# Semaphore counts in the expert loop: credits issued before the loop, waits raised to match, and debugging leftovers removed

A Trainium2 kernel in raw Bass, reviewed for correctness before it was run.

## The reference

~~~python
import math
import jax, jax.numpy as jnp
from jax import lax
import numpy as np
D_MODEL = 1024
BATCH = 1
SEQ = 1024
DEPTH = 1
GRID_W = 64
CTX_LEN = 256
EPS = 1e-6
MLA_HEADS = 8
MLA_Q_RANK = 256
MLA_KV_RANK = 128
MLA_NOPE = 64
MLA_ROPE = 32
MLA_V = 64
MLA_SCALE = (MLA_NOPE + MLA_ROPE) ** -0.5
ROPE_BASE = 10000.0
Q_BLOCK = 128
DN_HEADS = 4
DN_DK = 128
DN_DV = 128
DN_QKV = 2 * DN_HEADS * DN_DK + DN_HEADS * DN_DV
CONV_W = 5
CHUNK = 64
N_GROUPS = 4
EXPERTS_PER_GROUP = 8
N_EXPERTS = N_GROUPS * EXPERTS_PER_GROUP
TOP_K = 2
EXPERT_FF = 512
MOE_BLOCK = 128
MIX_WIDTH = MLA_HEADS * MLA_V + DN_HEADS * DN_DV
IN_SPLITS = (MLA_Q_RANK, MLA_KV_RANK, MLA_ROPE, DN_QKV, DN_HEADS * DN_DV, 2 * DN_HEADS, 2 * DN_HEADS)
IN_WIDTH = 2480
kernel_name = "hybrid_mla_gdn_hmoe_diffusion_block"
def rmsnorm(x, gain):
    xf = x.astype(jnp.float32)
    y = xf * lax.rsqrt(jnp.mean(xf * xf, axis=-1, keepdims=True) + EPS)
    return (y * gain.astype(jnp.float32)).astype(x.dtype)
def l2norm(t):
    tf = t.astype(jnp.float32)
    return tf * lax.rsqrt(jnp.sum(tf * tf, axis=-1, keepdims=True) + EPS)
def split_cols(t, sizes):
    return jnp.split(t, np.cumsum(sizes)[:-1].tolist(), axis=-1)
def axial_rope_angles(rows):
    row = jnp.repeat(jnp.arange(rows, dtype=jnp.float32), GRID_W)
    col = jnp.tile(jnp.arange(GRID_W, dtype=jnp.float32), rows)
    half = MLA_ROPE // 2
    inv_freq = ROPE_BASE ** (-jnp.arange(0, half, 2, dtype=jnp.float32) / half)
    ang = jnp.concatenate([row[:, None] * inv_freq, col[:, None] * inv_freq], axis=-1)
    return jnp.cos(ang), jnp.sin(ang)
def apply_rope(x, cos, sin):
    xp = x.astype(jnp.float32).reshape(*x.shape[:-1], MLA_ROPE // 2, 2)
    x0, x1 = xp[..., 0], xp[..., 1]
    out = jnp.stack([x0 * cos - x1 * sin, x0 * sin + x1 * cos], axis=-1)
    return out.reshape(x.shape).astype(x.dtype)
def mla_project(q_lat, kv_lat, k_rope, p):
    B, L, _ = q_lat.shape
    q = (rmsnorm(q_lat, p["mla_q_norm"]) @ p["w_q_up"]).reshape(B, L, MLA_HEADS, MLA_NOPE + MLA_ROPE)
    kv = (rmsnorm(kv_lat, p["mla_kv_norm"]) @ p["w_kv_up"]).reshape(B, L, MLA_HEADS, MLA_NOPE + MLA_V)
    return q[..., :MLA_NOPE], q[..., MLA_NOPE:], kv[..., :MLA_NOPE], k_rope, kv[..., MLA_NOPE:]
def mla_attend(qn, qr, kn, kr, v):
    s = jnp.einsum('bqhd,bkhd->bhqk', qn, kn) + jnp.einsum('bqhr,bkr->bhqk', qr, kr)
    prob = jax.nn.softmax(s.astype(jnp.float32) * MLA_SCALE, axis=-1).astype(v.dtype)
    return jnp.einsum('bhqk,bkhd->bqhd', prob, v)
def mla_latent_attention(qn, qr, kn, kr, v):
    B, L, H, _ = qn.shape
    nb = L // Q_BLOCK
    blocks = lambda t: t.reshape(B, nb, Q_BLOCK, *t.shape[2:]).swapaxes(0, 1)
    o = lax.map(lambda qs: mla_attend(qs[0], qs[1], kn, kr, v), (blocks(qn), blocks(qr)))
    return o.swapaxes(0, 1).reshape(B, L, H * MLA_V)
def short_conv(t, w):
    C = t.shape[-1]
    y = lax.conv_general_dilated(t, w[:, None, :], window_strides=(1,),
                                 padding=[(CONV_W // 2, CONV_W // 2)],
                                 dimension_numbers=('NWC', 'WIO', 'NWC'), feature_group_count=C)
    return jax.nn.silu(y)
def dn_inputs(qkv, b_logit, a_logit, p):
    B, L, _ = qkv.shape
    q, k, v = split_cols(short_conv(qkv, p["dn_conv"]), (DN_HEADS * DN_DK, DN_HEADS * DN_DK, DN_HEADS * DN_DV))
    q = l2norm(q.reshape(B, L, DN_HEADS, DN_DK)) * DN_DK ** -0.5
    k = l2norm(k.reshape(B, L, DN_HEADS, DN_DK))
    v = v.reshape(B, L, DN_HEADS, DN_DV).astype(jnp.float32)
    beta = jax.nn.sigmoid(b_logit.astype(jnp.float32).reshape(B, L, 2, DN_HEADS))
    g = -jnp.exp(p["dn_A_log"].astype(jnp.float32)) * jax.nn.softplus(
        a_logit.astype(jnp.float32).reshape(B, L, 2, DN_HEADS) + p["dn_dt_bias"].astype(jnp.float32))
    return q, k, v, g, beta
def gated_delta_chunked(q, k, v, g, beta, s0):
    B, L, H, DK = q.shape
    DV = v.shape[-1]
    n = L // CHUNK
    def to_chunks(t):
        t = jnp.moveaxis(t.astype(jnp.float32), 2, 1)
        return t.reshape(B, H, n, CHUNK, *t.shape[3:])
    q, k, v, g, beta = (to_chunks(t) for t in (q, k, v, g, beta))
    gc = jnp.cumsum(g, axis=-1)
    idx = jnp.arange(CHUNK)
    incl = idx[:, None] >= idx[None, :]
    strict = idx[:, None] > idx[None, :]
    decay = jnp.exp(jnp.where(incl, gc[..., :, None] - gc[..., None, :], -jnp.inf))
    kb = k * beta[..., None]
    lmat = jnp.where(strict, jnp.einsum('bhnid,bhnjd->bhnij', kb, k) * decay, 0.0)
    a = lmat + jnp.eye(CHUNK, dtype=jnp.float32)
    u = lax.linalg.triangular_solve(a, v * beta[..., None], left_side=True, lower=True, unit_diagonal=True)
    w = lax.linalg.triangular_solve(a, kb * jnp.exp(gc)[..., None], left_side=True, lower=True, unit_diagonal=True)
    intra = jnp.einsum('bhnid,bhnjd->bhnij', q, k) * decay
    q_dec = q * jnp.exp(gc)[..., None]
    k_dec = k * jnp.exp(gc[..., -1:] - gc)[..., None]
    g_last = jnp.exp(gc[..., -1])
    def step(S, xs):
        u_i, w_i, intra_i, qd_i, kd_i, gl_i = xs
        v_new = u_i - jnp.einsum('bhck,bhkv->bhcv', w_i, S)
        o_i = jnp.einsum('bhck,bhkv->bhcv', qd_i, S) + jnp.einsum('bhij,bhjv->bhiv', intra_i, v_new)
        S = S * gl_i[..., None, None] + jnp.einsum('bhck,bhcv->bhkv', kd_i, v_new)
        return S, o_i
    xs = tuple(jnp.moveaxis(t, 2, 0) for t in (u, w, intra, q_dec, k_dec, g_last))
    s_final, o = lax.scan(step, s0, xs)
    o = jnp.transpose(o, (1, 0, 3, 2, 4)).reshape(B, L, H, DV)
    return o, s_final
def bidir_scan(q, k, v, g, beta, s0_f, s0_b):
    flip = lambda t: jnp.flip(t, axis=1)
    o_f, s_f = gated_delta_chunked(q, k, v, g[:, :, 0], beta[:, :, 0], s0_f)
    o_b, s_b = gated_delta_chunked(flip(q), flip(k), flip(v), flip(g[:, :, 1]), flip(beta[:, :, 1]), s0_b)
    return o_f + flip(o_b), s_f, s_b
def dn_output(o, z, gain):
    B, L = o.shape[:2]
    zf = z.astype(jnp.float32).reshape(B, L, DN_HEADS, DN_DV)
    return (rmsnorm(o, gain) * jax.nn.silu(zf)).reshape(B, L, DN_HEADS * DN_DV)
def token_mixer(h, hc, cos, sin, p, with_ctx):
    B, L, _ = h.shape
    C = hc.shape[1]
    q_lat, kv_lat, k_rope, qkv, z, b_logit, a_logit = split_cols(h @ p["w_in"], IN_SPLITS)
    q_lat_c, kv_lat_c, k_rope_c, qkv_c, z_c, b_logit_c, a_logit_c = split_cols(hc @ p["w_in"], IN_SPLITS)
    qn, qr, kn, kr, v = mla_project(q_lat, kv_lat, k_rope, p)
    qr = apply_rope(qr, cos[None, :, None, :], sin[None, :, None, :])
    kr = apply_rope(kr, cos[None], sin[None])
    qn_c, qr_c, kn_c, kr_c, v_c = mla_project(q_lat_c, kv_lat_c, k_rope_c, p)
    mla_lat = mla_latent_attention(qn, qr, jnp.concatenate([kn, kn_c], axis=1),
                                   jnp.concatenate([kr, kr_c], axis=1), jnp.concatenate([v, v_c], axis=1))
    qd, kd, vd, gd, bd = dn_inputs(qkv, b_logit, a_logit, p)
    qd_c, kd_c, vd_c, gd_c, bd_c = dn_inputs(qkv_c, b_logit_c, a_logit_c, p)
    s0 = jnp.zeros((B, DN_HEADS, DN_DK, DN_DV), jnp.float32)
    o_c, s_ctx_f, s_ctx_b = bidir_scan(qd_c, kd_c, vd_c, gd_c, bd_c, s0, s0)
    o_l, _, _ = bidir_scan(qd, kd, vd, gd, bd, s_ctx_f, s_ctx_b)
    dn_lat = dn_output(o_l, z, p["dn_norm"]).astype(h.dtype)
    y_lat = jnp.concatenate([mla_lat, dn_lat], axis=-1) @ p["w_out"]
    if not with_ctx:
        return y_lat, None
    mla_ctx = mla_attend(qn_c, qr_c, kn_c, kr_c, v_c).reshape(B, C, MLA_HEADS * MLA_V)
    dn_ctx = dn_output(o_c, z_c, p["dn_norm"]).astype(hc.dtype)
    y_ctx = jnp.concatenate([mla_ctx, dn_ctx], axis=-1) @ p["w_out"]
    return y_lat, y_ctx
def moe_dispatch(h, expert_idx, combine_w, w1, w3, w2):
    N, D = h.shape
    NK = N * TOP_K
    flat_e = expert_idx.reshape(NK).astype(jnp.int32)
    order = jnp.argsort(flat_e)
    sorted_e = flat_e[order]
    counts = jnp.bincount(flat_e, length=N_EXPERTS).astype(jnp.int32)
    padded = (counts + MOE_BLOCK - 1) // MOE_BLOCK * MOE_BLOCK
    pad_end = jnp.cumsum(padded)
    pad_start = pad_end - padded
    start = jnp.cumsum(counts) - counts
    dest = pad_start[sorted_e] + jnp.arange(NK, dtype=jnp.int32) - start[sorted_e]
    n_blocks = -(-(NK + N_EXPERTS * (MOE_BLOCK - 1)) // MOE_BLOCK)
    rows = n_blocks * MOE_BLOCK
    row_token = jnp.full((rows,), N, jnp.int32).at[dest].set((order // TOP_K).astype(jnp.int32))
    block_expert = jnp.minimum(
        jnp.searchsorted(pad_end, jnp.arange(n_blocks, dtype=jnp.int32) * MOE_BLOCK, side='right'),
        N_EXPERTS - 1).astype(jnp.int32)
    h_pad = jnp.concatenate([h, jnp.zeros((1, D), h.dtype)], axis=0)
    xb = h_pad[row_token].reshape(n_blocks, MOE_BLOCK, D)
    def expert_block(args):
        xs, e = args
        return (jax.nn.silu(xs @ w1[e]) * (xs @ w3[e])) @ w2[e]
    yb = lax.map(expert_block, (xb, block_expert)).reshape(rows, D)
    slot = jnp.zeros((NK,), jnp.int32).at[order].set(dest)
    return jnp.einsum('nkd,nk->nd', yb[slot].reshape(N, TOP_K, D), combine_w)
def hier_moe(h, p):
    g_logits = (h @ p["w_router_group"] + p["b_router_group"]).astype(jnp.float32)
    grp = jnp.argmax(g_logits, axis=-1).astype(jnp.int32)
    p_grp = jnp.take_along_axis(jax.nn.softmax(g_logits, axis=-1), grp[:, None], axis=-1)
    e_all = (jnp.einsum('nd,gde->nge', h, p["w_router_expert"]) + p["b_router_expert"]).astype(jnp.float32)
    e_logits = jnp.take_along_axis(e_all, grp[:, None, None], axis=1)[:, 0]
    top_val, top_loc = lax.top_k(e_logits, TOP_K)
    combine = jax.nn.softmax(top_val, axis=-1) * p_grp
    expert_idx = grp[:, None] * EXPERTS_PER_GROUP + top_loc.astype(jnp.int32)
    return moe_dispatch(h, expert_idx, combine.astype(h.dtype), p["w_exp_gate"], p["w_exp_up"], p["w_exp_down"])
def layer_forward(x, xc, mod, mod_c, cos, sin, p, with_ctx):
    B, L, D = x.shape
    sh1, sc1, g1, sh2, sc2, g2 = jnp.split(mod[:, None, :], 6, axis=-1)
    csh1, csc1, cg1, csh2, csc2, cg2 = jnp.split(mod_c, 6, axis=-1)
    h = rmsnorm(x, p["norm_mix_pre"]) * (1 + sc1) + sh1
    hc = rmsnorm(xc, p["norm_mix_pre"]) * (1 + csc1) + csh1
    y, yc = token_mixer(h, hc, cos, sin, p, with_ctx)
    x = x + g1 * rmsnorm(y, p["norm_mix_post"])
    h = rmsnorm(x, p["norm_ffn_pre"]) * (1 + sc2) + sh2
    x = x + g2 * rmsnorm(hier_moe(h.reshape(B * L, D), p).reshape(B, L, D), p["norm_ffn_post"])
    if with_ctx:
        xc = xc + cg1 * rmsnorm(yc, p["norm_mix_post"])
        hc = rmsnorm(xc, p["norm_ffn_pre"]) * (1 + csc2) + csh2
        xc = xc + cg2 * rmsnorm(hier_moe(hc.reshape(-1, D), p).reshape(xc.shape), p["norm_ffn_post"])
    return x, xc
def setup_inputs(seed: int = 0) -> dict:
    key = jax.random.key(seed)
    ks = iter(jax.random.split(key, 40))
    nrm = lambda shape, scale: jax.random.normal(next(ks), shape, jnp.float32) * scale
    gain = lambda shape: 1.0 + nrm(shape, 0.02)
    L = DEPTH
    dt = jnp.exp(jax.random.uniform(next(ks), (L, 2, DN_HEADS), jnp.float32,
                                    minval=math.log(1e-3), maxval=math.log(1e-1)))
    a_init = jax.random.uniform(next(ks), (L, 2, DN_HEADS), jnp.float32, minval=1.0, maxval=16.0)
    return {
        "x": nrm((BATCH, SEQ, D_MODEL), 1.0),
        "c": nrm((BATCH, D_MODEL), 1.0),
        "ctx": nrm((BATCH, CTX_LEN, D_MODEL), 1.0),
        "c_ctx": nrm((D_MODEL,), 1.0),
        "w_ada": nrm((L, D_MODEL, 6 * D_MODEL), 0.5 * D_MODEL ** -0.5),
        "b_ada": nrm((L, 6 * D_MODEL), 0.02),
        "norm_mix_pre": gain((L, D_MODEL)),
        "norm_mix_post": gain((L, D_MODEL)),
        "norm_ffn_pre": gain((L, D_MODEL)),
        "norm_ffn_post": gain((L, D_MODEL)),
        "w_in": nrm((L, D_MODEL, IN_WIDTH), D_MODEL ** -0.5),
        "mla_q_norm": gain((L, MLA_Q_RANK)),
        "w_q_up": nrm((L, MLA_Q_RANK, MLA_HEADS * (MLA_NOPE + MLA_ROPE)), MLA_Q_RANK ** -0.5),
        "mla_kv_norm": gain((L, MLA_KV_RANK)),
        "w_kv_up": nrm((L, MLA_KV_RANK, MLA_HEADS * (MLA_NOPE + MLA_V)), MLA_KV_RANK ** -0.5),
        "dn_conv": nrm((L, CONV_W, DN_QKV), CONV_W ** -0.5),
        "dn_A_log": jnp.log(a_init),
        "dn_dt_bias": dt + jnp.log(-jnp.expm1(-dt)),
        "dn_norm": gain((L, DN_DV)),
        "w_out": nrm((L, MIX_WIDTH, D_MODEL), MIX_WIDTH ** -0.5),
        "w_router_group": nrm((L, D_MODEL, N_GROUPS), D_MODEL ** -0.5),
        "b_router_group": nrm((L, N_GROUPS), 0.01),
        "w_router_expert": nrm((L, N_GROUPS, D_MODEL, EXPERTS_PER_GROUP), D_MODEL ** -0.5),
        "b_router_expert": nrm((L, N_GROUPS, EXPERTS_PER_GROUP), 0.01),
        "w_exp_gate": nrm((L, N_EXPERTS, D_MODEL, EXPERT_FF), D_MODEL ** -0.5),
        "w_exp_up": nrm((L, N_EXPERTS, D_MODEL, EXPERT_FF), D_MODEL ** -0.5),
        "w_exp_down": nrm((L, N_EXPERTS, EXPERT_FF, D_MODEL), EXPERT_FF ** -0.5),
    }
def reference(x, c, ctx, c_ctx, w_ada, b_ada, norm_mix_pre, norm_mix_post, norm_ffn_pre, norm_ffn_post,
              w_in, mla_q_norm, w_q_up, mla_kv_norm, w_kv_up, dn_conv, dn_A_log, dn_dt_bias, dn_norm, w_out,
              w_router_group, b_router_group, w_router_expert, b_router_expert,
              w_exp_gate, w_exp_up, w_exp_down):
    ROWS = x.shape[1] // GRID_W
    cos, sin = axial_rope_angles(ROWS)
    silu_c = jax.nn.silu(c)
    silu_cc = jax.nn.silu(c_ctx)
    xc = ctx
    for layer in range(DEPTH):
        p = dict(w_in=w_in[layer], mla_q_norm=mla_q_norm[layer], w_q_up=w_q_up[layer],
                 mla_kv_norm=mla_kv_norm[layer], w_kv_up=w_kv_up[layer], dn_conv=dn_conv[layer],
                 dn_A_log=dn_A_log[layer], dn_dt_bias=dn_dt_bias[layer], dn_norm=dn_norm[layer],
                 w_out=w_out[layer], norm_mix_pre=norm_mix_pre[layer], norm_mix_post=norm_mix_post[layer],
                 norm_ffn_pre=norm_ffn_pre[layer], norm_ffn_post=norm_ffn_post[layer],
                 w_router_group=w_router_group[layer], b_router_group=b_router_group[layer],
                 w_router_expert=w_router_expert[layer], b_router_expert=b_router_expert[layer],
                 w_exp_gate=w_exp_gate[layer], w_exp_up=w_exp_up[layer], w_exp_down=w_exp_down[layer])
        mod = silu_c @ w_ada[layer] + b_ada[layer]
        mod_c = silu_cc @ w_ada[layer] + b_ada[layer]
        x, xc = layer_forward(x, xc, mod, mod_c, cos, sin, p, layer + 1 < DEPTH)
    return x
_drawn_inputs = setup_inputs
def setup_inputs(seed=0):
    import zlib
    import numpy as np
    out = dict(_drawn_inputs(seed))
    spreads = {}
    factors = {'norm_ffn_post': 8.0,
     'mla_q_norm': 5.366,
     'mla_kv_norm': 4.263,
     'b_router_group': 2.687,
     'b_router_expert': 3.29}
    for name, (base, spread) in spreads.items():
        noise = np.random.default_rng([zlib.crc32(name.encode()), seed]).standard_normal(out[name].shape)
        drawn = base * np.exp(spread * noise) if base else spread * noise
        out[name] = __import__('jax').numpy.asarray(drawn.astype(out[name].dtype))
    for name, factor in factors.items():
        out[name] = (out[name] * factor).astype(out[name].dtype)
    return out
~~~

## The kernel before

This version passed the check below.

Parts that the change does not touch are left out, as marked.

~~~python
from contextlib import ExitStack
import numpy as np
import concourse.bass as bass
from concourse import mybir
ALU = mybir.AluOpType
ACT = mybir.ActivationFunctionType
AX_X = mybir.AxisListType.X
F32 = mybir.dt.float32
BF16 = mybir.dt.bfloat16
I32 = mybir.dt.int32
U32 = mybir.dt.uint32
P = 128
D = 1024
KT = D // P
SEQ = 1024
CTX = 256
TOK = SEQ + CTX
TT = TOK // P
LT = SEQ // P
EPS = 1e-6
CHUNKS = [(0, 512), (512, 512), (1024, 256)]
H = 8
NOPE, ROPE, VD = 64, 32, 64
QR, KVR = 256, 128
SCALE = (NOPE + ROPE) ** -0.5
WA = QR + KVR + 16
DH = 4
DK = 128
CONV = 5
HALO = CONV // 2
CW = SEQ + CTX + 2 * HALO
RAW = CW + 2 * HALO
LEVELS = [2, 4, 8, 16, 32, 64]
E = 32
EG = 8
G = 4
TOPK = 2
FF = 512
FT = FF // P
EXTRA = TOPK * SEQ // P - 1
COLS = 48
RW = G + E
def shape_constants():
# ... lines 44 to 49 left out
    iota = np.tile(i[None, :], (P, 1)).astype(float)
    tok = (i[:, None] + P * np.arange(LT)[None, :]).astype(float)
    c["base"] = np.concatenate([ident, np.ones((P, P)), tri_f, tri_b], axis=1)
    steps = np.tile(P * np.arange(1.0, 9.0)[None, :], (P, 1))
    falling = np.tile(E - np.arange(float(E))[None, :], (P, 1))
# ... lines 55 to 72 left out
    c["rope"] = rope
    return {k: np.ascontiguousarray(v.astype(np.float32)) for k, v in c.items()}
class Banks:
    def __init__(self, full, free):
# ... lines 77 to 85 left out
    def bank(self, key):
        return self.jobs[key][0]
    def acquire(self, pe, key):
        bank, _, before = self.jobs[key]
        if before:
            pe.wait_ge(self.free_sem[bank], before)
        return bank
    def filled(self, ins, key):
        ins.then_inc(self.full_sem[self.jobs[key][0]], 1)
    def await_full(self, eng, key):
        bank, use, _ = self.jobs[key]
        eng.wait_ge(self.full_sem[bank], use)
        return bank
    def release(self, ins, key):
        ins.then_inc(self.free_sem[self.jobs[key][0]], 1)
# ... lines 101 to 110 left out
class Arena:
    def __init__(self, tensor, size):
        self.tensor, self.size, self.top = tensor, size, 0
    def take(self, *dims):
        n = int(np.prod(dims))
        v = self.tensor[:, self.top:self.top + n]
        self.top += n
        assert self.top <= self.size, self.top
        if len(dims) == 2:
            v = v.rearrange("p (a b) -> p a b", b=dims[1])
        elif len(dims) == 3:
            v = v.rearrange("p (a b c) -> p a b c", b=dims[1], c=dims[2])
        return v
def bc(ap, shape):
    return ap.unsqueeze(2).to_broadcast(shape)
def mid(ap, n):
    return ap.unsqueeze(1).to_broadcast([P, n, ap.shape[-1]])
def hybrid_block_kernel(nc, io, stop=99):
    with ExitStack() as ctx:
        sem = lambda name: ctx.enter_context(nc.semaphore(name))
        size = 53200
        arena = Arena(ctx.enter_context(nc.sbuf_tensor("arena", [P, size], F32)), size)
        ps = ctx.enter_context(nc.psum_tensor("ps", [P, 8, 512], F32))
        banks = Banks([sem(f"bank_full{b}") for b in range(8)], [sem(f"bank_read{b}") for b in range(8)])
        dram = lambda name, *shape: nc.dram_tensor(name, shape, F32, kind="Internal").ap()
# ... lines 136 to 186 left out
        junk = take(D // 2).bitcast(BF16)
        in_proj_top = arena.top
        gt_rows = rope_tmp[:, 0:2 * P]
        arena.top = mixer_top
# ... lines 191 to 196 left out
        U = take(2, 2, DH * P)
        T = take(2, DH * P)
        Y = take(2, DH * P)
        R, kd, Vn, o1, S = (take(2, DH * P) for _ in range(5))
        ks = take(DH * P)
        oacc = take(LT, DH * DK)
        dn_top = arena.top
        z_at, qk_at, v_at = persistent_top, persistent_top + LT * DH * DK, persistent_top + LT * DH * DK + DH * (SEQ + TOK)
        arena.top = z_at
# ... lines 206 to 215 left out
        V = take(TT * H, VD + 1)
        qb = take(SEQ).bitcast(BF16)
        kb = take(TOK).bitcast(BF16)
        PT = take(2, TT, 512)
        mx, rden = take(2, LT), take(LT, 4)
        ssd, rd = take(LT, DH), take(LT, DH)
        rot = take(512)
        assert arena.top <= dn_top - 4096 - 1536, arena.top
        WB = 3 * KT * FF
        wbuf = [arena.tensor[:, v_at:v_at + WB], arena.tensor[:, z_at:z_at + WB]]
# ... lines 226 to 231 left out
        x2 = take(LT, D)
        gate2 = take(D)
        w_rt, b_rt, logits = take(KT, RW), take(RW), take(LT, RW)
        route = take(2 * P + LT + 8 + E)
        cw = take(TOPK, LT)
        dest = take(TOPK * LT).bitcast(I32)
        idx = take(COLS + 2).bitcast(I32)
        table = take(64).bitcast(I32)
        idx_cur = take(2).bitcast(I32)
        ssf, rf = take(LT), take(LT)
        tmp_at = arena.top
        h2T = take(2, KT, P)
        xr = take(2, D)
        gate1 = take(D)
        junk3 = take(512).bitcast(BF16)
        ssy, ry = take(LT, 2), take(LT)
        ssz, rz = take(LT), take(LT)
        y_top = arena.top
        arena.top = tmp_at
        og, gx = take(LT * G), take(LT * G)
        em, tmp = take(LT * E), take(TOPK * LT * E)
        oh = take(TOPK, LT * E)
        mark, before = take(LT * E), take(LT * E)
        marks_all = take(E)
        small = [take(TOPK * LT) for _ in range(8)]
        gsum, vtop, ktop = take(LT), take(TOPK, LT), take(LT)
        cmp8 = take(TOPK * LT, 8)
        ext_b, base_row, flags = take(P), take(E), take(16)
        ext, end_col, n_ext = take(1), take(1), take(1)
        hot_r, hot_c = take(4, P), take(4, COLS + 2)
        assert arena.top <= y_top, (arena.top, y_top)
        print("columns", in_proj_top, dn_top, y_top, "of", size)
        oacc_at = dn_top - LT * DH * DK
        assert y_top <= oacc_at
        arena.top = oacc_at
        wo0 = take(KT, 512)
        arena.top = oacc_at
        xg, yo = take(2, D), take(2, D)
        arena.top = wo1_at
        xT = take(2, KT, P)
        hh, hid, hidT = take(FF), take(FF), take(FT, P)
        f_out = take(D)
        def f_at(t, k):
            n = TOPK * t + k
            return wbuf[1][:, n * D:(n + 1) * D] if n < 12 else wbuf[0][:, (n - 12) * D:(n - 11) * D]
        dve_step, act_step, pool_step = sem("dve_step"), sem("act_step"), sem("pool_step")
        consts_in, small_in = sem("consts_in"), sem("small_in")
        x_in = [sem(f"x_in{i}") for i in range(3)]
        ada_in = [sem(f"ada_in{i}") for i in range(2)]
        wr_in, wa_in, wz_in = sem("wr_in"), sem("wa_in"), sem("wz_in")
        wc_in = [sem(f"wc_in{i}") for i in range(3)]
        silu_c, ada_used = sem("silu_c"), sem("ada_used")
        x_sd, xn_ready, mix_mod = sem("x_sd"), sem("xn_ready"), sem("mix_mod")
        a_sd, an_ready = sem("a_sd"), sem("an_ready")
        raw_edge, conv_done, silu_done, sq_done, norm_done = (
            sem("raw_edge"), sem("conv_done"), sem("silu_done"), sem("sq_done"), sem("norm_done"))
        eps_set = sem("eps_set")
        gate_a, gate_b, gate_c, gate_d, gate_e, gate_f, gate_g = (sem(f"gate_{x}") for x in "abcdefg")
        rows_out, masks_in, dn_start, s_zero = sem("rows_out"), sem("masks_in"), sem("dn_start"), sem("s_zero")
        two = lambda name: [sem(name + x) for x in ("_fwd", "_bwd")]
        rows_in, gm_ready, et_ready, lt_done, u0_ready, nlm_ready, r_ready, o_used = (
            two(x) for x in ("rows_in", "gm_ready", "et_ready", "lt_done", "u0_ready", "nlm_ready", "r_ready", "o_used"))
        att_in, att_set, dn_sq, dn_ss, dn_sd, dn_rn, dn_out = (
# ... lines 295 to 298 left out
        x2_ready, r_exp, r_expd, r_exp2, r_exp2d, marks_set, ext_set, base_set, flag_set, hot_set, route_set = (
            sem(x) for x in ("x2_ready", "r_exp", "r_expd", "r_exp2", "r_exp2d", "marks_set", "ext_set", "base_set", "flag_set",
                             "hot_set", "route_set"))
        gate_in, up_in, down_in, tok_in, y_out = ([sem(f"{x}{i}") for i in range(2)] for x in ("gate_in", "up_in", "down_in", "tok_in", "y_out"))
        xt_full, xt_done, g_full, u_full, hs_done, h_done, ht_full, ht_done, d_full, y_done, idx_set = (
            sem(x) for x in ("xt_full", "xt_done", "g_full", "u_full", "hs_done", "h_done", "ht_full", "ht_done", "d_full", "y_done", "idx_set"))
        zero_out = sem("zero_out")
        pool_tick, f_in, f_sum, f_ss, f_sd, f_done, all_in = (
# ... lines 307 to 310 left out
        def chans(n):
            return CHUNKS[:2] if n < DH else CHUNKS
        def chunk_of(i, d):
            order = [8, 9] + list(range(LT)) if d == 0 else [9, 8] + list(range(LT - 1, -1, -1))
            return order[i]
        def gate_cols(d, c):
            at = (d * TT + c) * DH
            return slice(at, at + DH)
        dn_order = []
        for i in range(TT + 1):
# ... lines 321 to 439 left out
        def _(sp):
# ... lines 441 to 518 left out
            def expert_rows(e):
                one = lambda w: w[0][bass.ds(e, 1)]
                return (one(io["w_exp_gate"]).rearrange("a (p j) f -> (a p) j f", j=KT),
                        one(io["w_exp_up"]).rearrange("a (p j) f -> (a p) j f", j=KT),
                        one(io["w_exp_down"]).rearrange("a (p j) f -> (a p) j f", j=FT))
# ... lines 524 to 539 left out
            sp.wait_ge(route_set, 1)
            pairs = sp.value_load(table[0:1, 60:61], min_val=E // 2, max_val=COLS // 2)
            with sp.Fori(1, pairs) as i:
                for par in range(2):
                    e = sp.value_load(table[0:1, bass.ds(2 * i + par, 1)], min_val=0, max_val=E - 1)
# ... lines 545 to 557 left out
        def _(pe):
# ... lines 559 to 571 left out
            def ada_slot_free(m):
                pe.wait_ge(banks.full_sem[banks.bank(("mod", m))], banks.jobs[("mod", m)][1])
                pe.sem_inc(ada_used, 1)
            pe.wait_ge(silu_c, 1)
            pe.wait_ge(consts_in, 16)
# ... lines 577 to 653 left out
            for stage, i, d, level in dn_order:
                c, lat, par = chunk_of(i, d), i >= 2, i % 2
                tok = slice(c * P, (c + 1) * P)
                of = lambda buf: lambda h: buf[:, h * P:(h + 1) * P]
                kc, qc, vc = (lambda h: kT[:, h, tok]), (lambda h: qT[:, h, tok]), (lambda h: vT[:, h, tok])
                if stage == "gram":
# ... lines 660 to 665 left out
                elif stage == "t2":
                    pe.wait_ge(u0_ready[d], i + 1)
                    heads(("t2", i, d), of(U[:, par, d]), None, transpose=True)
                elif stage == "Y":
                    pe.wait_ge(nlm_ready[d], 6 * i + level + 1)
                    banks.await_read(pe, ("t2", i, d) if level == 0 else ("T", i, d, level - 1))
                    heads(("Y", i, d, level), of(nlm[:, d, level]), of(T[:, d]))
                elif stage == "TU":
                    banks.await_read(pe, ("Y", i, d, level))
                    if level > 0:
                        banks.await_read(pe, ("U", i, d, level - 1))
                    if level < 5:
                        heads(("T", i, d, level), of(U[:, par, d]), of(Y[:, d]))
                    heads(("U", i, d, level), of(Y[:, d]), of(U[:, par, d]))
                elif stage == "KS":
                    if i == 0:
                        pe.wait_ge(s_zero, 1)
                    else:
                        banks.await_read(pe, ("SU", i - 1, d))
                    heads(("KS", i, d), kc, of(S[:, d]))
                    if lat:
                        heads(("QS", i, d), qc, of(S[:, d]))
                elif stage == "V":
                    banks.await_read(pe, ("U", i, d, 5))
                    pe.wait_ge(r_ready[d], i + 1)
                    heads(("V", i, d), of(U[:, par, d]), of(R[:, d]))
                elif stage == "OS":
                    banks.await_read(pe, ("V", i, d))
                    banks.await_read(pe, ("tk", i, d))
                    if i < TT - 1:
                        heads(("SU", i, d), of(kd[:, d]), of(Vn[:, d]))
                    if lat:
                        banks.await_read(pe, ("gQ", i, d))
                        heads(("I", i, d), of(intra[:, par, d]), of(Vn[:, d]))
            pe.wait_ge(att_in, 48)
            pe.wait_ge(att_set, 1)
# ... lines 702 to 806 left out
                    banks.filled(ins, ("rt", t))
            strict, iota = route[:, 0:P], route[:, P:2 * P]
            pe.wait_ge(marks_set, 1)
            b = banks.acquire(pe, ("rank",))
            pe.matmul(ps[:, b, 0:LT * E], strict, mark, start=True, stop=False)
            banks.filled(pe.matmul(ps[:, b, 0:LT * E], ones, before, start=False, stop=True), ("rank",))
            b = banks.acquire(pe, ("count",))
            banks.filled(pe.matmul(ps[0:E, b, 0:8], marks_all, ones[:, 0:8], start=True, stop=True), ("count",))
            pe.wait_ge(ext_set, 1)
            b = banks.acquire(pe, ("base",))
            pe.matmul(ps[:, b, 0:E], ext_b[0:E, :], strict[0:E, 0:E], start=True, stop=True, skip_group_check=True)
            pe.matmul(ps[:, b, E:E + 1], ext_b[0:E, :], ones[0:E, 0:1], start=False, stop=True, skip_group_check=True)
            banks.filled(pe.matmul(ps[0:E, b, 64:65], tri_f[0:E, 0:E], ext[0:E, :], start=False, stop=True, skip_group_check=True), ("base",))
            pe.wait_ge(flag_set, 1)
            b = banks.acquire(pe, ("eid",))
            banks.filled(pe.matmul(ps[0:1, b, 0:16], ones[0:E, 0:1], flags[0:E, :], start=True, stop=True), ("eid",))
            b = banks.acquire(pe, ("idx",))
            for n in range(TOPK * LT):
                pe.wait_ge(hot_set, n + 1)
                ins = pe.matmul(ps[:, b, 0:COLS + 2], hot_r[:, n % 4], hot_c[:, n % 4], start=(n == 0), stop=(n == TOPK * LT - 1))
                if n < TOPK * LT - 1:
                    ins.then_inc(idx_set, 1)
            banks.filled(ins, ("idx",))
            pe.wait_ge(route_set, 1)
            for b in range(8):
                if moe_idle[b]:
                    pe.wait_ge(banks.free_sem[b], moe_idle[b])
            def turn_tokens(slot):
                for j in range(KT):
                    ins = pe.transpose(ps[:, j // 4, (j % 4) * P:(j % 4 + 1) * P], xg[:, slot, j::KT], ident)
                ins.then_inc(xt_full, 1)
            pe.wait_ge(tok_in[0], 16)
            turn_tokens(0)
            pairs = pe.value_load(table[0:1, 60:61], min_val=E // 2, max_val=COLS // 2)
            with pe.Fori(0, pairs) as i:
                for par in range(2):
                    n = 2 * i + par
                    pe.wait_ge(xt_done, 2 * n + 2)
                    pe.wait_ge(hs_done, n)
                    pe.wait_ge(gate_in[par], 16 * i + 16)
                    for k in range(KT):
                        ins = pe.matmul(ps[:, 2, :], xT[:, par, k, :], w_gate[par][:, k, :], start=(k == 0), stop=(k == KT - 1))
                    ins.then_inc(g_full, 1)
                    pe.wait_ge(h_done, n)
                    pe.wait_ge(up_in[par], 16 * i + 16)
                    for k in range(KT):
                        ins = pe.matmul(ps[:, 3, :], xT[:, par, k, :], w_up[par][:, k, :], start=(k == 0), stop=(k == KT - 1))
                    ins.then_inc(u_full, 1)
                    pe.wait_ge(tok_in[1 - par], 16 * i + 16 + 16 * par)
                    turn_tokens(1 - par)
                    pe.wait_ge(h_done, n + 1)
                    pe.wait_ge(ht_done, n)
                    for j in range(FT):
                        ins = pe.transpose(ps[:, 4, j * P:(j + 1) * P], hid[:, j::FT], ident)
                    ins.then_inc(ht_full, 1)
                    pe.wait_ge(ht_done, n + 1)
                    pe.wait_ge(y_done, 2 * n)
                    pe.wait_ge(down_in[par], 16 * i + 16)
                    for half in range(2):
                        for j in range(FT):
                            ins = pe.matmul(ps[:, 5 + half, :], hidT[:, j, :], w_down[par][:, j, half * 512:(half + 1) * 512],
                                            start=(j == 0), stop=(j == FT - 1))
                    ins.then_inc(d_full, 1)
        @block.scalar
        def _(act):
            step = Chain(act, act_step)
            act.wait_ge(small_in, 16 * 14)
            act.wait_ge(eps_set, 1)
            act.activation(sc_col.rearrange("p k w -> p w k"), c_col, ACT.Silu).then_inc(silu_c, 1)
            step(act.activation(neg_a, neg_a, ACT.Exp))
            def x_stats(t):
                act.wait_ge(x_in[t % 3], 16 * (t // 3 + 1))
                step(act.activation(junk, x_ring[:, t % 3, :], ACT.Square, scale=D ** -0.5, accum_out=ssx[:, t:t + 1]))
                act.activation(sdx[:, t:t + 1], ssx[:, t:t + 1], ACT.Sqrt, bias=eps_col).then_inc(x_sd, 1)
            x_stats(0)
            act.wait_ge(mix_mod, 1)
            for t in range(TT):
                if t + 1 < TT:
                    x_stats(t + 1)
                w = 0 if t < LT else 1
                b = banks.await_full(act, ("xT", t, 0))
                for j in range(4):
                    ins = act.activation(hT[:, j, t * P:(t + 1) * P], ps[:, b, j * P:(j + 1) * P], ACT.Identity,
                                         bias=modc[:, 0, w, j:j + 1], scale=mix_scale[:, w, j:j + 1])
                banks.release(ins, ("xT", t, 0))
            for t in range(TT):
                b = banks.await_full(act, ("A", t))
                step(act.activation(junk[:, 0:QR], ps[:, b, 0:QR], ACT.Square, scale=QR ** -0.5, accum_out=ss_a[:, t, 0:1]))
# ... lines 895 to 988 left out
            for u in range(LT + 3):
                if u < LT:
                    for half in range(2):
                        b = banks.await_full(act, ("y", u, half))
                        ins = act.activation(junk3[:, 0:512], ps[:, b, :], ACT.Square, scale=D ** -0.5, accum_out=ssy[:, u, half:half + 1])
                        if half == 0:
                            step(ins)
                    ins.then_inc(y_ss, 1)
                    act.wait_ge(y_sd, u + 1)
                    act.activation(ry[:, u:u + 1], ry[:, u:u + 1], ACT.Sqrt, bias=eps_col).then_inc(x2_sd, 1)
                    act.wait_ge(x2_ready, u + 1)
                    step(act.activation(junk3, x2[:, u], ACT.Square, scale=D ** -0.5, accum_out=ssz[:, u:u + 1]))
                    act.activation(rz[:, u:u + 1], ssz[:, u:u + 1], ACT.Sqrt, bias=eps_col).then_inc(x2_ss, 1)
                if 0 <= u - 2 < LT:
                    t = u - 2
                    b = banks.await_full(act, ("x2T", t, 0))
                    for j in range(4):
                        ins = act.activation(h2T[:, t % 2, j, :], ps[:, b, j * P:(j + 1) * P], ACT.Identity,
                                             bias=modc[:, 3, 0, j:j + 1], scale=ffn_scale[:, j:j + 1])
                    banks.release(ins, ("x2T", t, 0))
            act.wait_ge(r_exp, 1)
            act.activation(gx, gx, ACT.Exp).then_inc(r_expd, 1)
            act.wait_ge(r_exp2, 1)
            act.activation(small[1][:, 0:LT], small[0][:, 0:LT], ACT.Exp).then_inc(r_exp2d, 1)
            def modulate_half(slot):
                for j in range(4):
                    ins = act.activation(xT[:, slot, j, :], ps[:, 0, j * P:(j + 1) * P], ACT.Identity,
                                         bias=modc[:, 3, 0, j:j + 1], scale=ffn_scale[:, j:j + 1])
                ins.then_inc(xt_done, 1)
            act.wait_ge(route_set, 1)
            act.wait_ge(zero_out, 16)
            act.wait_ge(xt_full, 1)
            modulate_half(0)
            pairs = act.value_load(table[0:1, 60:61], min_val=E // 2, max_val=COLS // 2)
            with act.Fori(0, pairs) as i:
                for par in range(2):
                    n = 2 * i + par
                    act.wait_ge(g_full, n + 1)
                    act.wait_ge(h_done, n)
                    act.activation(hh, ps[:, 2, :], ACT.Silu).then_inc(hs_done, 1)
                    act.wait_ge(xt_full, n + 2)
                    modulate_half(1 - par)
                    act.wait_ge(ht_full, n + 1)
                    act.activation(hidT, ps[:, 4, :].rearrange("p (a b) -> p a b", b=P), ACT.Copy).then_inc(ht_done, 1)
                    act.wait_ge(d_full, n + 1)
                    act.wait_ge(y_out[par], 16 * i)
                    act.activation(yo[:, par, 0:512], ps[:, 5, :], ACT.Copy).then_inc(y_done, 1)
                    act.wait_ge(y_done, 2 * n + 2)
                    act.dma_start(yb_dram[bass.ds(n * P, P), :], yo[:, par, :]).then_inc(y_out[par], 16)
            for t in range(LT):
                act.wait_ge(f_sum, t + 1)
                step(act.activation(xg[:, 0, :], f_at(t, 0), ACT.Square, scale=D ** -0.5, accum_out=ssf[:, t:t + 1]))
                act.activation(rf[:, t:t + 1], ssf[:, t:t + 1], ACT.Sqrt, bias=eps_col).then_inc(f_sd, 1)
        @block.gpsimd
        def _(pool):
            step = Chain(pool, pool_step)
            pool.memset(zero, 0.0)
            pool.memset(eps_col, EPS).then_inc(eps_set, 1)
            banks.await_full(pool, ("mod", 5))
            step(pool.memset(raw.rearrange("p a b -> p (a b)"), 0.0))
            pool.sem_inc(raw_edge, 1)
            for n in range(8):
                width = SEQ if n < DH else CW
                pool.wait_ge(silu_done, n + 1)
                if n >= 1:
                    banks.await_full(pool, ("ss", n - 1, len(chans(n - 1)) - 1))
                pool.tensor_tensor(sq[:, 0:width], acc[:, n % 2, 0:width], acc[:, n % 2, 0:width], ALU.mult).then_inc(sq_done, 1)
            pool.wait_ge(silu_done, 12)
            pool.wait_ge(norm_done, 8)
            pool.wait_ge(conv_done, 12)
            banks.await_full(pool, ("qkv", 11, 2))
            pool.wait_ge(masks_in, 16)
            pool.memset(S.rearrange("p a b -> p (a b)"), 0.0).then_inc(s_zero, 1)
            for stage, i, d, level in dn_order:
                c, par = chunk_of(i, d), i % 2
                if stage == "gram":
                    pool.wait_ge(rows_in[d], 16 * (i + 1))
                    if i >= 1:
                        pool.wait_ge(nlm_ready[d], 6 * i)
# ... lines 1068 to 1098 left out
            for par in range(2):
                step(pool.tensor_copy(ka[64:96, par, :], krT[64:96, :]))
            pool.sem_inc(att_set, 1)
            for t in range(LT):
                if t >= 2:
# ... lines 1104 to 1112 left out
                pool.tensor_copy(qb[0:96, par * SEQ:(par + 1) * SEQ], qa[0:96, par, :]).then_inc(qb_ready, 1)
                banks.await_read(pool, ("ku", h, 2))
                banks.await_read(pool, ("ku", h, 1))
                pool.tensor_copy(kb[0:96, par * TOK:(par + 1) * TOK], ka[0:96, par, :]).then_inc(qb_ready, 1)
            cast(0)
            for t in range(LT):
                pool.wait_ge(dn_rn, t + 1)
                pool.tensor_tensor(oacc[:, t], oacc[:, t], z[:, t], ALU.mult).then_inc(dn_out, 1)
            for h in range(1, H):
                cast(h)
            def gather(slot, col, count):
                pool.tensor_copy(idx_cur[:, slot:slot + 1], idx[:, col]).then_inc(idx_set, 1)
                pool.wait_ge(idx_set, count)
                pool.sem_inc(pool_tick, 1)
                pool.indirect_dma_start(out=xg[:, slot, :], out_offset=None, in_=xn_dram,
                                        in_offset=bass.IndirectOffsetOnAxis(idx_cur[:, slot:slot + 1], axis=0)).then_inc(tok_in[slot], 16)
            made = TOPK * LT - 1
            pool.wait_ge(route_set, 1)
            pool.wait_ge(xn_out, 16 * LT)
            for slot in range(2):
                gather(slot, slice(slot, slot + 1), made + slot + 1)
            pairs = pool.value_load(table[0:1, 60:61], min_val=E // 2, max_val=COLS // 2)
            with pool.Fori(1, pairs) as i:
                for par in range(2):
                    pool.wait_ge(xt_full, 2 * i + par - 1)
                    pool.sem_inc(pool_tick, 1)
                    gather(par, bass.ds(2 * i + par, 1), 2 * i + (made + par + 1))
            pool.wait_ge(xt_full, 2 * pairs)
            pool.sem_inc(pool_tick, 1)
            gather(0, slice(COLS, COLS + 1), 2 * pairs + (made + 1))
            for par in range(2):
                pool.wait_ge(y_out[par], 16 * pairs)
                pool.sem_inc(pool_tick, 1)
            for t in range(LT):
                for k in range(TOPK):
                    pool.indirect_dma_start(out=f_at(t, k), out_offset=None, in_=yb_dram,
                                            in_offset=bass.IndirectOffsetOnAxis(dest[:, k * LT + t:k * LT + t + 1], axis=0)).then_inc(f_in, 16)
                    pool.wait_ge(f_in, 16 * (TOPK * t + k + 1))
        @block.vector
        def _(dve):
            step = Chain(dve, dve_step)
            def x_norm(t):
                dve.wait_ge(x_sd, t + 1)
                step(dve.reciprocal(rx[:, t:t + 1], sdx[:, t:t + 1]))
                dve.tensor_scalar(x_ring[:, t % 3, :], x_ring[:, t % 3, :], rx[:, t:t + 1], None, ALU.mult).then_inc(xn_ready, 1)
            def mod_out(m):
                b = banks.await_full(dve, ("mod", m))
                banks.release(dve.tensor_tensor(modc[:, m], ps[:, b, 0:2 * KT].rearrange("p (j w) -> p w j", w=2),
                                                mid(b_ada[:, m, :], 2), ALU.add), ("mod", m))
            x_norm(0)
            for m in range(2):
                mod_out(m)
            banks.await_read(dve, ("mod", 1))
            dve.scalar_tensor_tensor(mix_scale, modc[:, 1], 1.0, mid(gains[:, 0, :], 2), ALU.add, ALU.mult).then_inc(mix_mod, 1)
            dve.wait_ge(mix_mod, 1)
            for t in range(TT):
                if t + 1 < TT:
                    x_norm(t + 1)
                w = 0 if t < LT else 1
                b = banks.await_full(dve, ("xT", t, 1))
                for j in range(4):
                    ins = dve.tensor_scalar(hT[:, 4 + j, t * P:(t + 1) * P], ps[:, b, j * P:(j + 1) * P],
                                            mix_scale[:, w, 4 + j:5 + j], modc[:, 0, w, 4 + j:5 + j], ALU.mult, ALU.add)
# ... lines 1176 to 1227 left out
            banks.await_read(dve, ("gc",))
            dve.sem_inc(gate_f, 1)
            b = banks.await_full(dve, ("gT",))
            banks.release(dve.tensor_copy(gt_rows[0:n80, :], ps[0:n80, b, 0:2 * P]), ("gT",))
# ... lines 1232 to 1422 left out
            banks.await_read(dve, ("count",))
            dve.sem_inc(ext_set, 1)
            b = banks.await_full(dve, ("base",))
            dve.tensor_copy(base_row, ps[:, b, 0:E])
# ... lines 1427 to 1441 left out
            step(dve.tensor_reduce(q, cmp8, AX_X, ALU.add))
            step(dve.scalar_tensor_tensor(r, q, -float(P), rank, ALU.mult, ALU.add))
            step(dve.tensor_scalar(pos, q, 0.0, None, ALU.is_gt))
            step(dve.scalar_tensor_tensor(col, base_k, float(E - 1), q, ALU.add, ALU.add))
            step(dve.tensor_tensor(col, col, expert, ALU.subtract))
            step(dve.tensor_tensor(col, col, pos, ALU.mult))
            step(dve.tensor_tensor(col, col, expert, ALU.add))
            step(dve.scalar_tensor_tensor(dest, col, float(P), r, ALU.mult, ALU.add))
            for n in range(TOPK * LT):
                if n >= 4:
                    dve.wait_ge(idx_set, n - 3)
                step(dve.tensor_scalar(hot_r[:, n % 4], iota, r[:, n:n + 1], None, ALU.is_equal))
                dve.tensor_scalar(hot_c[:, n % 4], iota[:, 0:COLS + 2], col[:, n:n + 1], tok_id[:, n % LT:n % LT + 1],
                                  ALU.is_equal, ALU.mult).then_inc(hot_set, 1)
            b = banks.await_full(dve, ("eid",))
            step(dve.memset(table[0:1, :], 0))
            step(dve.tensor_copy(table[0:1, 0:E], iota[0:1, 0:E]))
            banks.release(dve.tensor_scalar(table[0:1, E:COLS], ps[0:1, b, 0:16], float(E - 1), None, ALU.min), ("eid",))
            step(dve.tensor_scalar(cmp8[0:1, 0], iota[0:1, 0:8], 2.0, n_ext[0:1, :], ALU.mult, ALU.is_lt))
            step(dve.tensor_reduce(ext[0:1, :], cmp8[0:1, 0], AX_X, ALU.add))
            step(dve.tensor_scalar(table[0:1, 60:61], ext[0:1, :], float(E // 2), None, ALU.add))
            b = banks.await_full(dve, ("idx",))
            banks.release(dve.tensor_copy(idx, ps[:, b, 0:COLS + 2]), ("idx",))
            banks.await_read(dve, ("idx",))
            dve.sem_inc(route_set, 1)
            def modulate_half(slot):
                for j in range(4, KT):
                    ins = dve.tensor_scalar(xT[:, slot, j, :], ps[:, 1, (j - 4) * P:(j - 3) * P], ffn_scale[:, j:j + 1],
                                            modc[:, 3, 0, j:j + 1], ALU.mult, ALU.add)
                ins.then_inc(xt_done, 1)
            dve.wait_ge(route_set, 1)
            dve.wait_ge(xt_full, 1)
            modulate_half(0)
            pairs = dve.value_load(table[0:1, 60:61], min_val=E // 2, max_val=COLS // 2)
            with dve.Fori(0, pairs) as i:
                for par in range(2):
                    n = 2 * i + par
                    dve.wait_ge(u_full, n + 1)
                    dve.wait_ge(hs_done, n + 1)
                    dve.wait_ge(ht_full, n)
                    dve.tensor_tensor(hid, hh, ps[:, 3, :], ALU.mult).then_inc(h_done, 1)
                    dve.wait_ge(xt_full, n + 2)
                    modulate_half(1 - par)
                    dve.wait_ge(d_full, n + 1)
                    dve.wait_ge(y_out[par], 16 * i)
                    dve.tensor_copy(yo[:, par, 512:D], ps[:, 6, :]).then_inc(y_done, 1)
            for t in range(LT):
                dve.wait_ge(f_in, 16 * TOPK * (t + 1))
                step(dve.tensor_scalar(f_at(t, 0), f_at(t, 0), cw[:, 0, t:t + 1], None, ALU.mult))
                dve.scalar_tensor_tensor(f_at(t, 0), f_at(t, 1), cw[:, 1, t:t + 1], f_at(t, 0), ALU.mult, ALU.add).then_inc(f_sum, 1)
                dve.wait_ge(f_sum, t + 1)
                dve.wait_ge(f_sd, t + 1)
                step(dve.reciprocal(rf[:, t:t + 1], rf[:, t:t + 1]))
                step(dve.scalar_tensor_tensor(f_at(t, 0), f_at(t, 0), rf[:, t:t + 1], gate2, ALU.mult, ALU.mult))
                dve.tensor_tensor(x2[:, t], x2[:, t], f_at(t, 0), ALU.add).then_inc(f_done, 1)
        return locals()
def lay_out(inputs):
    a = {k: np.ascontiguousarray(v) for k, v in inputs.items()}
    a["q_gain_cols"] = a.pop("mla_q_norm")[0].reshape(2, 128).T
    w_in = a.pop("w_in")[0]
    q, kv, kr, qkv, zz, b, g = np.split(w_in, np.cumsum([256, 128, 32, 1536, 512, 8, 8])[:-1].tolist(), axis=1)
    swap = np.arange(32) ^ 1
    a["w_in_a"] = np.concatenate([q, kv, b, g], axis=1)
    a["w_in_r"] = np.concatenate([kr, kr[:, swap]] * 2, axis=1)
    a["w_in_z"], a["w_in_qkv"] = zz, qkv
    a["conv_cols"] = a.pop("dn_conv")[0].reshape(5, 12, 128).transpose(2, 1, 0).reshape(128, 60)
    wq = a.pop("w_q_up")[0].reshape(256, 8, 96)
    a["w_q_up4"] = np.concatenate([wq, wq[:, :, 64 + swap]], axis=2).reshape(256, 1024)
    wkv = a.pop("w_kv_up")[0].reshape(128, 8, 128)
    a["w_k_up"] = wkv[:, :, :64].reshape(128, 512)
    a["w_v_up"] = wkv[:, :, 64:].reshape(128, 512)
    a["w_router"] = np.concatenate([a.pop("w_router_group")[0], a.pop("w_router_expert")[0].transpose(1, 0, 2).reshape(1024, 32)], axis=1)
    a["b_router"] = np.concatenate([a.pop("b_router_group")[0], a.pop("b_router_expert")[0].reshape(32)])
    return {k: np.ascontiguousarray(v) for k, v in a.items()}
def kernel(**inputs):
    import concourse.bacc as bacc
    from concourse.bass_utils import run_bass_kernel_spmd
    nc = bacc.Bacc("TRN2", target_bir_lowering=False, num_devices=1)
    arrays = lay_out(inputs)
    arrays.update({f"k_{k}": v for k, v in shape_constants().items()})
    io, feed = {}, {}
    for name, a in arrays.items():
        feed[f"in_{name}"] = a
        io[name] = nc.dram_tensor(f"in_{name}", a.shape, mybir.dt.from_np(a.dtype), kind="ExternalInput").ap()
    io["out"] = nc.dram_tensor("out", (1, SEQ, D), F32, kind="ExternalOutput").ap()
    hybrid_block_kernel(nc, io)
    result = run_bass_kernel_spmd(nc, [feed], core_ids=[0])
    return result.results[0]["out"]
~~~

## The change

The expert loop's reuse waits used to start at zero on the first trip. The change gives each such semaphore one credit before the loop: 1 for `hs_done`, `h_done`, `ht_full`, `ht_done` and `y_done`, and 16 for each `y_out`. Every wait on them rises by the same amount, so no wait in the loop asks for zero and the ordering is meant to stay as it was. A `print` of arena columns and a `return locals()` are dropped as well.

~~~diff
--- before.py
+++ after.py
@@ -259,9 +259,8 @@
         ext_b, base_row, flags = take(P), take(E), take(16)
         ext, end_col, n_ext = take(1), take(1), take(1)
         hot_r, hot_c = take(4, P), take(4, COLS + 2)
         assert arena.top <= y_top, (arena.top, y_top)
-        print("columns", in_proj_top, dn_top, y_top, "of", size)
         oacc_at = dn_top - LT * DH * DK
         assert y_top <= oacc_at
         arena.top = oacc_at
         wo0 = take(KT, 512)
@@ -834,34 +833,35 @@
             def turn_tokens(slot):
                 for j in range(KT):
                     ins = pe.transpose(ps[:, j // 4, (j % 4) * P:(j % 4 + 1) * P], xg[:, slot, j::KT], ident)
                 ins.then_inc(xt_full, 1)
+            pe.sem_inc(ht_full, 1)
             pe.wait_ge(tok_in[0], 16)
             turn_tokens(0)
             pairs = pe.value_load(table[0:1, 60:61], min_val=E // 2, max_val=COLS // 2)
             with pe.Fori(0, pairs) as i:
                 for par in range(2):
                     n = 2 * i + par
                     pe.wait_ge(xt_done, 2 * n + 2)
-                    pe.wait_ge(hs_done, n)
+                    pe.wait_ge(hs_done, n + 1)
                     pe.wait_ge(gate_in[par], 16 * i + 16)
                     for k in range(KT):
                         ins = pe.matmul(ps[:, 2, :], xT[:, par, k, :], w_gate[par][:, k, :], start=(k == 0), stop=(k == KT - 1))
                     ins.then_inc(g_full, 1)
-                    pe.wait_ge(h_done, n)
+                    pe.wait_ge(h_done, n + 1)
                     pe.wait_ge(up_in[par], 16 * i + 16)
                     for k in range(KT):
                         ins = pe.matmul(ps[:, 3, :], xT[:, par, k, :], w_up[par][:, k, :], start=(k == 0), stop=(k == KT - 1))
                     ins.then_inc(u_full, 1)
                     pe.wait_ge(tok_in[1 - par], 16 * i + 16 + 16 * par)
                     turn_tokens(1 - par)
-                    pe.wait_ge(h_done, n + 1)
-                    pe.wait_ge(ht_done, n)
+                    pe.wait_ge(h_done, n + 2)
+                    pe.wait_ge(ht_done, n + 1)
                     for j in range(FT):
                         ins = pe.transpose(ps[:, 4, j * P:(j + 1) * P], hid[:, j::FT], ident)
                     ins.then_inc(ht_full, 1)
-                    pe.wait_ge(ht_done, n + 1)
-                    pe.wait_ge(y_done, 2 * n)
+                    pe.wait_ge(ht_done, n + 2)
+                    pe.wait_ge(y_done, 2 * n + 1)
                     pe.wait_ge(down_in[par], 16 * i + 16)
                     for half in range(2):
                         for j in range(FT):
                             ins = pe.matmul(ps[:, 5 + half, :], hidT[:, j, :], w_down[par][:, j, half * 512:(half + 1) * 512],
@@ -1016,25 +1016,29 @@
                                          bias=modc[:, 3, 0, j:j + 1], scale=ffn_scale[:, j:j + 1])
                 ins.then_inc(xt_done, 1)
             act.wait_ge(route_set, 1)
             act.wait_ge(zero_out, 16)
+            for ahead in (hs_done, ht_done, y_done):
+                act.sem_inc(ahead, 1)
+            for ahead in y_out:
+                act.sem_inc(ahead, 16)
             act.wait_ge(xt_full, 1)
             modulate_half(0)
             pairs = act.value_load(table[0:1, 60:61], min_val=E // 2, max_val=COLS // 2)
             with act.Fori(0, pairs) as i:
                 for par in range(2):
                     n = 2 * i + par
                     act.wait_ge(g_full, n + 1)
-                    act.wait_ge(h_done, n)
+                    act.wait_ge(h_done, n + 1)
                     act.activation(hh, ps[:, 2, :], ACT.Silu).then_inc(hs_done, 1)
                     act.wait_ge(xt_full, n + 2)
                     modulate_half(1 - par)
-                    act.wait_ge(ht_full, n + 1)
+                    act.wait_ge(ht_full, n + 2)
                     act.activation(hidT, ps[:, 4, :].rearrange("p (a b) -> p a b", b=P), ACT.Copy).then_inc(ht_done, 1)
                     act.wait_ge(d_full, n + 1)
-                    act.wait_ge(y_out[par], 16 * i)
+                    act.wait_ge(y_out[par], 16 * i + 16)
                     act.activation(yo[:, par, 0:512], ps[:, 5, :], ACT.Copy).then_inc(y_done, 1)
-                    act.wait_ge(y_done, 2 * n + 2)
+                    act.wait_ge(y_done, 2 * n + 3)
                     act.dma_start(yb_dram[bass.ds(n * P, P), :], yo[:, par, :]).then_inc(y_out[par], 16)
             for t in range(LT):
                 act.wait_ge(f_sum, t + 1)
                 step(act.activation(xg[:, 0, :], f_at(t, 0), ACT.Square, scale=D ** -0.5, accum_out=ssf[:, t:t + 1]))
@@ -1140,9 +1144,9 @@
             pool.wait_ge(xt_full, 2 * pairs)
             pool.sem_inc(pool_tick, 1)
             gather(0, slice(COLS, COLS + 1), 2 * pairs + (made + 1))
             for par in range(2):
-                pool.wait_ge(y_out[par], 16 * pairs)
+                pool.wait_ge(y_out[par], 16 * pairs + 16)
                 pool.sem_inc(pool_tick, 1)
             for t in range(LT):
                 for k in range(TOPK):
                     pool.indirect_dma_start(out=f_at(t, k), out_offset=None, in_=yb_dram,
@@ -1469,22 +1473,23 @@
                     ins = dve.tensor_scalar(xT[:, slot, j, :], ps[:, 1, (j - 4) * P:(j - 3) * P], ffn_scale[:, j:j + 1],
                                             modc[:, 3, 0, j:j + 1], ALU.mult, ALU.add)
                 ins.then_inc(xt_done, 1)
             dve.wait_ge(route_set, 1)
+            dve.sem_inc(h_done, 1)
             dve.wait_ge(xt_full, 1)
             modulate_half(0)
             pairs = dve.value_load(table[0:1, 60:61], min_val=E // 2, max_val=COLS // 2)
             with dve.Fori(0, pairs) as i:
                 for par in range(2):
                     n = 2 * i + par
                     dve.wait_ge(u_full, n + 1)
-                    dve.wait_ge(hs_done, n + 1)
-                    dve.wait_ge(ht_full, n)
+                    dve.wait_ge(hs_done, n + 2)
+                    dve.wait_ge(ht_full, n + 1)
                     dve.tensor_tensor(hid, hh, ps[:, 3, :], ALU.mult).then_inc(h_done, 1)
                     dve.wait_ge(xt_full, n + 2)
                     modulate_half(1 - par)
                     dve.wait_ge(d_full, n + 1)
-                    dve.wait_ge(y_out[par], 16 * i)
+                    dve.wait_ge(y_out[par], 16 * i + 16)
                     dve.tensor_copy(yo[:, par, 512:D], ps[:, 6, :]).then_inc(y_done, 1)
             for t in range(LT):
                 dve.wait_ge(f_in, 16 * TOPK * (t + 1))
                 step(dve.tensor_scalar(f_at(t, 0), f_at(t, 0), cw[:, 0, t:t + 1], None, ALU.mult))
@@ -1493,9 +1498,8 @@
                 dve.wait_ge(f_sd, t + 1)
                 step(dve.reciprocal(rf[:, t:t + 1], rf[:, t:t + 1]))
                 step(dve.scalar_tensor_tensor(f_at(t, 0), f_at(t, 0), rf[:, t:t + 1], gate2, ALU.mult, ALU.mult))
                 dve.tensor_tensor(x2[:, t], x2[:, t], f_at(t, 0), ALU.add).then_inc(f_done, 1)
-        return locals()
 def lay_out(inputs):
     a = {k: np.ascontiguousarray(v) for k, v in inputs.items()}
     a["q_gain_cols"] = a.pop("mla_q_norm")[0].reshape(2, 128).T
     w_in = a.pop("w_in")[0]
~~~

## The check

The check is the build for the chip, then a run in the instruction-level simulator with its race detector on. The run must end, and the outputs must be finite and agree with the reference within bounds. The ways it can end:

A. it passes
B. a data race: two accesses to the same memory (SBUF, PSUM or DRAM) that nothing orders, a PSUM bank conflict among them
C. a semaphore race: a wait that different increments can meet, or an increment or clear that is not ordered with a wait and can change what the wait sees
D. deadlock or hang: instructions wait on each other for ever, whether the build finds the cycle, the simulator stops, or the run times out
E. NaN or inf turns up in an output or on the way
F. wrong values: finite, but they differ from the reference by more than the check allows
G. a read of memory that was never written or still holds another tile's data, or an access out of bounds
H. the build refuses the kernel: no space, an operand or instruction that the hardware rules do not allow, or a check of the builder such as low-precision accumulation
I. the chip stops the program with an error

## The review, before the run

Below, n = 2i + par. A credit is safe only if every wait on its semaphore moved by the same amount and the credit does not itself depend on the loop.

**`hs_done`** (credit by act)
- PE waits n+1 before rewriting bank 2. The Silu of trip n needs `g_full` from after that wait, so the count is at most n+1 there and all n earlier Silus are required.
- DVE waits n+2 before reading `hh`. The next Silu needs `h_done >= n+2`, so the wait is exact.

**`h_done`** (credit by dve)
- PE waits n+1 before rewriting bank 3, and n+2 before transposing `hid`.
- Act waits n+1 before rewriting `hh`. The multiply of trip n needs `hs_done >= n+2`, so it cannot satisfy that wait early.

**`ht_full`** (credit by PE)
- DVE waits n+1 before overwriting `hid`, so the transposes of trip n-1 must be complete.
- Act waits n+2 before reading bank 4.

**`ht_done`** (credit by act)
- PE waits n+1 before writing bank 4 and n+2 before reading `hidT`. Both moved by one.

**`y_done`** has two producers, act and dve, plus one credit.
- PE waits 2n+1 before overwriting banks 5 and 6. Both copies of trip n sit behind `d_full >= n+1`, which PE raises later. The count is therefore at most 2n+1, and neither producer can stand in for the other.
- Act waits 2n+3 before the store of `yo`. The maximum there is 1 + 2(n+1), so both halves are required.

**`y_out[par]`** (credit of 16 by act, then 16 per store)
- Act and dve wait 16i+16 before refilling `yo[:, par]`. At i=0 the credit meets it; at i=1 it takes 32, so the first store must have landed.
- Only one store per parity is in flight, because the next is issued behind that wait.
- Pool's `pool.wait_ge(y_out[par], 16 * pairs + 16)` moved too. Left at `16 * pairs`, it would have let the last store race with the gathers of `yb_dram`. With 24 pairs the count is 400.

**Deadlock.** The act credits come after `route_set` and `zero_out`, which act already waited for before `modulate_half(0)`, and PE already needed that for `xt_done >= 2`. They precede act's wait on `xt_full`. PE's credit precedes `turn_tokens(0)` and DVE's follows `route_set`. No credit stands behind a loop instruction, so trip 0 has 1 or 16 everywhere it asks for it.

**Unchanged counts.** `xt_full`, `xt_done`, `g_full`, `u_full`, `d_full`, `tok_in` and the weight semaphores have no credit, and their waits did not move. In the visible code every wait on a credited semaphore moved. The sync engine's weight loop is not shown. Its buffers are freed naturally by `g_full`, `u_full` and `d_full`, so a hidden wait on a credited semaphore is unlikely.

**Memory, shapes, numerics.** No operand, slice, bank or arithmetic differs. The wait expressions have forms already used (`16 * i + 16`, `n + 2`, `2 * n + c`), so register use should hardly change. `kernel` ignores the return value of `hybrid_block_kernel`, so dropping `return locals()` is harmless. `y_top` and `in_proj_top` do not depend on the `print`.

**Least trusted place.** `for ahead in y_out: act.sem_inc(ahead, 16)` raises a DMA semaphore from an engine. The Trainium skill's page "DMA: Bandwidth & Descriptors" asks for a dedicated semaphore that is 0 at its first DMA use, and here it is 16. A builder or race detector that enforces this would object. By count the scheme is sound: the engine increment precedes the first store in act's own program, and each wait is a multiple of 16 that needs every increment so far. `sem_inc` itself is used throughout the passing version.

Chances: A 85, B 2, C 4, D 3, E 0.5, F 1, G 0.5, H 3, I 1.

Forecast: A

## The result

The version passed the check.

## Which parts matter

Each of these was run through the same check:

- the change without its part at lines 857 to 1020 (from `pe.wait_ge(h_done, n + 1)`) of the kernel before: deadlocked ("DeadlockException: Deadlock detected! / simulate(): machine quiescent with 5 timeline(s) still parked — deadlock: /   core 0 I-11474: parked on SemWait { wait: SyncWait { sync_type: semaphore, id: 217, ant_name: Some("u_full"), wait_mode: sem_ge_reg, wait_value: None, wait_reg: Some("DVE_tmp_11470") }, receive_overhead_ns: 11 }")
- the change without its part at lines 1027 to 1036 (from `act.wait_ge(h_done, n)`) of the kernel before: failed with a data race ("PsumBankConflict: PSUM bank conflict (core 0): PE WRITE(ps) and the earlier Activation READ(ps) both use PSUM bank 4, partitions 0-31, and nothing orders them: the earlier instruction is Activation instruction #825 and engine PE is only synchronized with Activation instructions through #820. Two engines may not access one 2048-byte PSUM bank within the same 32-partition quadrant at the same time, reads included and whether or not their bytes overlap (here partitions 0-127 on Activation and 0-127 on PE): the bank is one single-ported RAM per partition and")
- the change without its part at lines 1480 to 1497 (from `dve.wait_ge(hs_done, n + 1)`) of the kernel before: failed with a data race ("RaceCondition: Single-core race (core 0) / READ(arena) without proper synchronization with prior op WRITE(arena) which is Activation instruction #820, but this READ is only synchronized with Activation instructions through #819. / Prior Instruction I-8494 : ACT Activation wait:S[h_done]>=R[Activation_tmp_8490] out=[dt.float32@arena_set+30595:[[53200, 128], [1, 512]]] in=[dt.float32@ps_set+1024:[[4096, 128], [1, 512]], 0, 1, 0] func=ActivationFunctionType.Silu  update:S[hs_done]++1")

## Why

The change shifts six kinds of count by a constant: 1 on `hs_done`, `h_done`, `ht_full`, `ht_done` and `y_done`, and 16 on each `y_out`. It holds because every wait in the printed code on a shifted semaphore rose with its credit. No credit stands behind a loop instruction.

**Credits come first.** On the first trip PE reaches `pe.wait_ge(hs_done, n + 1)`, which asks for 1, before its gate matmuls. The Silu that also raises `hs_done` stands behind `act.wait_ge(g_full, n + 1)`, and PE raises `g_full` only after those matmuls. Only the credit `for ahead in (hs_done, ht_done, y_done):` can supply that 1.

The run without the part from `pe.wait_ge(h_done, n + 1)` also lost these act credits, while PE's raised `hs_done` wait stayed. It deadlocked with five timelines parked. The one quoted is DVE on `u_full`, which PE raises later in its body than the stuck wait. That PE is parked on `hs_done` follows from the code; the message does not print it.

**Act's waits had to rise with the PE and DVE credits.** PE issues `pe.sem_inc(ht_full, 1)` before the loop. With act's old wait of n + 1, that credit alone admits the copy of bank 4 on the first trip, before PE's transposes.

The run without act's raised waits failed on this bank: PE WRITE against the earlier Activation READ #825, with PE synchronized only through #820. PE's own `ht_done` wait does not help, since on the first trip the credit meets it. The raised `act.wait_ge(ht_full, n + 2)` puts the copy behind the transposes of its own trip.

**DVE's waits had to rise with act's credit.** `dve.wait_ge(hs_done, n + 2)` guards the read of `hh`. At n + 1 the credit stands in for the Silu. The run without the raised DVE waits reported an unordered READ of arena against the Silu, #820, whose update is `S[hs_done]++1`.

**`y_done` has two producers.** Act stores `yo` after `act.wait_ge(y_done, 2 * n + 3)`. One credit plus two copies per trip gives 1 + 2(n + 1), exactly that value, so both halves must be in. At 2n + 2, the credit and act's own copy would be enough on the first trip. That wait was among those put back in the second run, but the bank 4 conflict came first, so this slip is not shown on its own.

**`y_out` and the last store.** A credit of 16 and one store per parity and pair give 16 * pairs + 16, which `pool.wait_ge(y_out[par], 16 * pairs + 16)` requires in full. Left at `16 * pairs`, it could pass before the last store of that parity, and the gathers from `yb_dram` would follow. That variant was not run.

**Not settled.** No run isolates the `h_done` credit, the `ht_full` credit or Pool's wait. Each of the three runs put back several lines at once, so each shows only its first failure. Dropping the `print` and `return locals()` was not tested apart, though `kernel` ignores the return value. The lines left out are covered only by the pass of the whole version.

## On a chip

The skill page "DMA: Bandwidth & Descriptors" states that a DMA semaphore must be 0 at its first DMA use, while `act.sem_inc(ahead, 16)` has raised each `y_out` to 16 before the first store. The simulator accepted this, but it breaks that rule, and nothing shown says how a chip takes it.

## The review in hindsight

The forecast was right. The deciding step was the pairing of each semaphore's credit with all its waits, closed by the line "In the visible code every wait on a credited semaphore moved." The runs with parts left out confirm that pairing where they reach: missing act credits gave a deadlock, and act's or DVE's unraised waits gave races on bank 4 and on `hh`. The review had already named the exact counts at those places: n+2 on `ht_full` before reading bank 4, and n+2 on `hs_done` before reading `hh`.

Its least trusted place, raising `y_out` from an engine ahead of the DMA, drew no objection from the build or the race detector. The step about the sync engine's weight loop rested on likelihood, because that code is not printed in full, and the review said so.

## What to carry to other kernels

When a semaphore is given a credit before a loop, list every wait on it on all engines, after the loop as well, and raise each by exactly that credit. A wait raised without its credit can deadlock on the first trip. A credit with a wait left behind lets the credit stand in for a real producer, and some trip, or the code after the loop, can then read or write too early. Then check that no credit stands behind something that waits for it. A credit on a semaphore that a DMA raises goes against the page quoted under On a chip, which wants it at 0 at its first DMA use; in this kernel the credit on `y_out` passed the check all the same, and nothing shown says how a chip takes it.
